# A change to a kernel

A Trainium2 kernel in raw Bass. Each change is traced through the code before it is run; then its result is given, and at the end why.

## The inputs

From the reference program:

~~~python
D_MODEL = 1024
BATCH = 1
SEQ = 256
DEPTH = 2
A_HEAD_DIM = 64
A_HEADS = D_MODEL // A_HEAD_DIM
DILATED_PAIRS = ((128, 1), (512, 4), (2048, 16))
DBLK = 128
MLA_HEADS = D_MODEL // 64
Q_RANK = 3 * D_MODEL // 8
KV_RANK = D_MODEL // 4
NOPE_DIM = 64
ROPE_DIM = 32
QK_DIM = NOPE_DIM + ROPE_DIM
V_DIM = 64
QBLK = 128
ROPE_THETA = 10000.0
N_EXPERTS = 64
N_GROUPS = 8
TOPK_GROUPS = 4
TOP_K = 6
EXPERT_DIM = D_MODEL // 4
SHARED_DIM = D_MODEL // 4
ROUTED_SCALE = 2.5
EXPERT_BLOCK = 256
NORM_EPS = 1e-6
kernel_name = 'yoco_dilated_mla_moe_adaln_block'
_drawn_inputs = setup_inputs
def setup_inputs(seed: int = 0) -> dict:
    key = jax.random.key(seed)
    ks = jax.random.split(key, 40)
    ctr = [0]
    def nxt():
        ctr[0] += 1
        return ks[ctr[0] - 1]
    f32 = jnp.float32
    D = D_MODEL
    n_a, n_b = _layer_split()
    def w(shape, fan_in, scale=1.0):
        return jax.random.normal(nxt(), shape, f32) * (scale * fan_in ** -0.5)
    def gain(shape):
        return 1.0 + 0.05 * jax.random.normal(nxt(), shape, f32)
    def small(shape, s):
        return s * jax.random.normal(nxt(), shape, f32)
    x = jax.random.normal(nxt(), (BATCH, SEQ, D), f32)
    c = jax.random.normal(nxt(), (BATCH, D), f32)
    pos = (jnp.arange(SEQ, dtype=jnp.int32)[None, :]
           + jax.random.randint(nxt(), (BATCH, 1), 0, 64, dtype=jnp.int32))
    return {
        'x': x, 'c': c, 'pos': pos,
        'ada_w': w((DEPTH, D, 6 * D), D, 0.5),
        'ada_b': small((DEPTH, 6 * D), 0.05),
        'norm1_g': gain((DEPTH, D)),
        'norm2_g': gain((DEPTH, D)),
        'a_w_qkv': w((n_a, D, 3 * A_HEADS * A_HEAD_DIM), D),
        'a_q_norm': gain((n_a, A_HEAD_DIM)),
        'a_k_norm': gain((n_a, A_HEAD_DIM)),
        'a_w_o': w((n_a, A_HEADS * A_HEAD_DIM, D), A_HEADS * A_HEAD_DIM),
        'kv_ada_w': w((D, 2 * D), D, 0.5),
        'kv_ada_b': small((2 * D,), 0.05),
        'kv_norm_g': gain((D,)),
        'kv_w_down': w((D, KV_RANK + ROPE_DIM), D),
        'kv_latent_norm': gain((KV_RANK,)),
        'kv_w_uk': w((KV_RANK, MLA_HEADS * NOPE_DIM), KV_RANK),
        'kv_w_uv': w((KV_RANK, MLA_HEADS * V_DIM), KV_RANK),
        'kv_k_norm': gain((QK_DIM,)),
        'b_w_dq': w((n_b, D, Q_RANK), D),
        'b_q_latent_norm': gain((n_b, Q_RANK)),
        'b_w_uq': w((n_b, Q_RANK, MLA_HEADS * QK_DIM), Q_RANK),
        'b_q_norm': gain((n_b, QK_DIM)),
        'b_w_o': w((n_b, MLA_HEADS * V_DIM, D), MLA_HEADS * V_DIM),
        'moe_w_router': w((DEPTH, D, N_EXPERTS), D),
        'moe_router_bias': small((DEPTH, N_EXPERTS), 0.01),
        'moe_w_gate_up': w((DEPTH, N_EXPERTS, D, 2 * EXPERT_DIM), D),
        'moe_w_down': w((DEPTH, N_EXPERTS, EXPERT_DIM, D), EXPERT_DIM),
        'moe_shared_gate_up': w((DEPTH, D, 2 * SHARED_DIM), D),
        'moe_shared_down': w((DEPTH, SHARED_DIM, D), SHARED_DIM),
    }
def setup_inputs(seed=0):
    import zlib
    import numpy as np
    out = dict(_drawn_inputs(seed))
    spreads = {}
    factors = {'kv_norm_g': 4.284,
     'kv_latent_norm': 3.358,
     'kv_k_norm': 5.584,
     'b_q_latent_norm': 4.97,
     'b_q_norm': 7.57}
    for name, (base, spread) in spreads.items():
        noise = np.random.default_rng([zlib.crc32(name.encode()), seed]).standard_normal(out[name].shape)
        drawn = base * np.exp(spread * noise) if base else spread * noise
        out[name] = __import__('jax').numpy.asarray(drawn.astype(out[name].dtype))
    for name, factor in factors.items():
        out[name] = (out[name] * factor).astype(out[name].dtype)
    return out
~~~

## The kernel

This version passes the check below. Parts that the changes do not touch are left out, as marked.

~~~python
import itertools
from contextlib import ExitStack
import numpy as np
import concourse.bass as bass
from concourse import mybir
P = 128
F32 = mybir.dt.float32
F32R = mybir.dt.float32r
I32 = mybir.dt.int32
ALU = mybir.AluOpType
ACT = mybir.ActivationFunctionType
AX_X = mybir.AxisListType.X
# ... lines 13 to 43 left out
PASSES, PARTS, RANK_OF = [], [], []
# ... lines 45 to 76 left out
NP = len(PASSES)
# ... lines 78 to 81 left out
PASS_OF = {j: p for p in range(NP) for j in positions(p)}
def weight_items(p):
    js = positions(p)
    if WHOLE_FROM <= p < NP - 1:
# ... lines 86 to 98 left out
def reading_order():
    turns = []
    for p in range(NP):
# ... lines 102 to 113 left out
def assign_units():
    turn_of = {turn: i for i, turn in enumerate(reading_order())}
    def turn_read(item):
        kind, j, half = item
# ... lines 118 to 126 left out
    for p in range(2, NP):
        loads.append([item for item in weight_items(p) if item not in unit] + ([SHARED] if p == SHARED_DOWN - 1 else []))
        for item in loads[-1]:
# ... lines 130 to 133 left out
            elif WHOLE_FROM <= p < NP - 1:
# ... lines 135 to 186 left out
def build(nc: bass.Bass, t: dict, out: bass.AP):
    with ExitStack() as ctx:
        sems = {}
        def sem(name):
            if name not in sems:
                sems[name] = ctx.enter_context(nc.semaphore(name))
            return sems[name]
        def sb(name, shape, dt=F32, scope=ctx):
            return scope.enter_context(nc.sbuf_tensor(name, shape, dt))
        bank = [ctx.enter_context(nc.psum_tensor(f"bank{i}", [P, 512], F32)) for i in range(8)]
# ... lines 197 to 448 left out
        squares = qT[:, 8:16, :].rearrange("p k n -> p (k n)").rearrange("p (i d) -> p i d", i=4)
# ... lines 450 to 463 left out
        GU_BANK = [{1: 2, 2: 4}.get(p, 5) for p in range(NP)]
# ... lines 465 to 471 left out
        def _(sp):
# ... lines 473 to 530 left out
            for l in range(2):
# ... lines 532 to 586 left out
                else:
                    sp.wait_ge(sem("x_part"), 8)
                    gate_bias(1, 1)
                    fixed_loads(1, EARLY_UNITS[5:6])
                    sp.wait_ge(sem("row_sb"), PART_ROW + 1)
                    router_load(1)
                    fixed_loads(1, EARLY_UNITS[1:2])
                    load_chunks(order[done:done + 2])
                    sp.wait_ge(sem("ada_4_used"), KT - ADA_4_PE)
                    fixed_loads(1, EARLY_UNITS[7:8])
                    load_chunks(order[done + 2:done + 5])
                    done += 5
                    sp.wait_ge(sem("qk_ss"), 1)
                    wo_last_load(1)
                    for j, i in enumerate((2, 3, 4, 6)):
                        sp.wait_ge(sem("uq_ps"), j + 1)
                        fixed_loads(1, EARLY_UNITS[i:i + 1])
                    sp.wait_ge(sem("ada_sums"), SUMS_TURN[4])
                    fixed_loads(1, EARLY_UNITS[0:1])
                    load_chunks(order[done:cut[l]])
                    done = cut[l]
                sp.wait_ge(sem("x_part"), 8 * l + 4)
                if l == 0:
                    sp.wait_ge(sem("ada_sums"), SUMS_TURN[3])
                else:
                    sp.wait_ge(sem("gate_ps"), 8)
                fixed_loads(l, LATE_UNITS)
                fixed_loads(l, LAST_UNITS)
                sp.wait_ge(sem("order"), l + 1)
                for items in LOADS:
                    index = {j: sp.value_load(tab_i[0:1, j:j + 1], min_val=0, max_val=E - 1)
                             for j in sorted({j for _, j, _ in items if j != "shared"})}
                    for item in items:
                        if items is LOADS[-1] and item[0] == "dn":
                            last_down(l, item, index[item[1]], 0)
                        else:
                            unit_load(l, item, index.get(item[1]))
                    if items is LOADS[-1]:
                        for item in items:
                            if item[0] == "dn":
                                last_down(l, item, index[item[1]], 1)
                def ada_4_load(k):
                    u = ADA_4_UNIT[k]
                    wait_read(sp, 0, USERS[u][-1])
                    sp.dma_start(ada_4[k].rearrange("p (a n) -> p a n", a=1),
                                 t["ada_w"][1].rearrange("(p k) n -> p k n", k=KT)[:, k:k + 1, ADA:2 * ADA])\
                      .then_inc(sem(f"unit_in{u}"), 16)
                def unit_ring_load(name):
                    wait_read(sp, 0, USERS[unit_of_ring[ring_of(number[name])]][-1])
                    load_chunks([name])
                if l == 0:
                    for k in range(ADA_4_PE):
                        ada_4_load(k)
                    sp.wait_ge(sem("gu_done0"), 2 * (NP - 2))
                    load_chunks([("kvd", 1, 0)])
                    unit_ring_load(("kvd", 1, 1))
                    ada_4_load(3)
                    unit_ring_load(("dq", 1, 0))
                    unit_ring_load(("dq", 1, 1))
                    for k in range(4, 7):
                        ada_4_load(k)
                sp.wait_ge(sem("table"), l + 1)
                sp.wait_ge(sem(f"gu_done{l}"), 2 * NP)
                sp.wait_ge(sem(f"down_done{l}"), 2 * NP)
                trips = sp.value_load(tab_i[0:1, ITEMS:ITEMS + 1], min_val=NP, max_val=NP + OVER // 2)
                with sp.If(trips > NP):
                    with sp.Fori(NP, trips) as p:
                        sp.wait_ge(sem(f"gu_done{l}"), 2 * p)
                        sp.wait_ge(sem(f"down_done{l}"), 2 * p)
                        for u in range(2):
                            e = sp.value_load(tab_i[0:1, bass.ds(2 * p + (E + u - 2 * NP), 1)], min_val=0, max_val=E - 1)
                            sp.dma_start(w_gu_0[u][:, :, :], gu_src[l](e)).then_inc(sem(f"over_in{l}"), 16)
                            sp.dma_start(w_dn_0[u], dn_src[l](e)).then_inc(sem(f"over_in{l}"), 16)
                if l == 0:
                    sp.wait_ge(sem("routed"), 4)
                    load_chunks([("uk", 1, 0)])
                    ada_4_load(7)
                    for j, u in enumerate(UQ_UNIT):
                        sp.dma_start(uq_w[j], by_rows(t["b_w_uq"][0])[:, :, j * QW:(j + 1) * QW])\
                          .then_inc(sem(f"unit_in{u}"), 16)
                    done += RING
            for half in range(2):
                c = slice(half * 512, (half + 1) * 512)
                sp.wait_ge(sem("x_part"), 13 + half)
                sp.wait_ge(sem("x_act"), 1 + half)
                sp.dma_start(out[0].rearrange("(t p) d -> p t d", p=P)[:, :, c], x[:, :, c]).then_inc(sem("stored"), 16)
            sp.wait_ge(sem("stored"), 32)
        @block.tensor
        def _(pe):
            def use(name):
                i = number[name]
                pe.wait_ge(sem(f"chunk_in{ring_of(i)}"), 16 * (i // RING + 1))
                return slot(name)
            def used(name, ins):
                ins.then_inc(sem(f"chunk_used{ring_of(number[name])}"), 1)
            def mm(o, a, b, first, last):
                return nc.tensor.matmul(o, a, b, start=first, stop=last)
            def tr(o, a, rows=P):
                return nc.tensor.transpose(o, a, const("ident")[0:rows, 0:rows])
            def fill(n, w=None, b=5):
                w = cst if w is None else w
                for _ in range(n):
                    mm(bank[b][:, 0:N], w[:, 0:P], w[:, 0:N], True, True)
            def ada_4_steps():
                for k in range(ADA_4_PE):
                    wait_between(pe, ADA_4_UNIT[k])
                    for q in range(4):
                        last = mm(bank[7][32 * q:32 * q + 1, :], csilu[:, k:k + 1], ada_4[k][:, q * 512:(q + 1) * 512],
                                  k == 0, k == ADA_4_PE - 1)
                last.then_inc(sem("ada_sums"), 1)
            def norm_transposes(n):
                if n == 2:
                    ada_4_steps()
                if n != 3:
                    fill(1)
                for j in range(4):
                    if j % 2 == 0:
                        pe.wait_ge(sem("xn_ready"), 2 * n + 1 + j // 2)
                    for kk in range(2):
                        for ti in range(NT):
                            k = 2 * j + kk
                            last = tr(bank[j][:, kk * N + ti * P:kk * N + (ti + 1) * P], xn[:, ti, k * P:(k + 1) * P])
                    last.then_inc(sem("xT_ps"), 1)
            def ada_columns(g, b=7):
                pe.wait_ge(sem("row_sb"), ROW_TURN[g] + 1)
                for m in range(4):
                    last = mm(bank[b][:, m:m + 13:4], row_of[g][:, m * P:(m + 1) * P], const("quarters"), True, True)
                last.then_inc(sem("ada_ps"), 1)
            def ada_sums(g):
                pe.wait_ge(sem("mod_sb"), ADA_TURN[g])
                pe.wait_ge(sem("gate_sb"), GATES_BY[g])
                if g == 4:
                    pe.wait_ge(sem("ada_4_used"), KT - ADA_4_PE)
                else:
                    freed(pe, ("ada", g, KT - 1))
                if g in ADA_IN_WO:
                    pe.wait_ge(sem("x_part"), 8 * ADA_IN_WO.index(g) + 1)
                sums = ada_4[ADA_4_ACC] if g == 4 else acc
                for q in range(4):
                    last = mm(bank[7][32 * q:32 * q + 1, :], const("ones")[:, 0:1], sums[:, q * 512:(q + 1) * 512], True, True)
                last.then_inc(sem("ada_sums"), 1)
            def ada_steps(g, k0, k1):
                for k in range(k0, k1):
                    w = use(("ada", g, k))
                    for q in range(4):
                        last = mm(bank[7][32 * q:32 * q + 1, :], csilu[:, k:k + 1], w[:, 0, q * 512:(q + 1) * 512], k == 0,
                                  k == KT - 1)
                    used(("ada", g, k), last)
            def gate_half(n, half, b=7):
                g = GATE_GROUP[n]
                q = 2 * (n % 2) + half
                if n != 1:
                    pe.wait_ge(sem("mod_sb"), ADA_TURN[g] + 1)
                if n != 1 and b == 7:
                    pe.wait_ge(sem("gate_sb"), 2 * n + half)
                mm(bank[b][:, :], const("quarters")[:, q:q + 1].broadcast_to([P, P]), row_of[g][:, :], True, True)\
                    .then_inc(sem("gate_ps"), 1)
            def moe_modulation():
                freed(pe, ("ada", 5, KT - 1))
                for m in range(KT):
                    last = mm(bank[5][:, m:m + 1], acc[:, m * P:(m + 1) * P], const("ones")[:, 0:1], True, True)
                last.then_inc(sem("ada_ps"), 1)
                pe.wait_ge(sem("x_part"), 9)
                for half, b in enumerate((7, 6)):
                    mm(bank[b][:, :], const("ones"), acc[:, D + half * 512:D + (half + 1) * 512], True, True)\
                        .then_inc(sem("gate_ps"), 1)
            def attention(l, q_of, k_of):
                heads, pairs = H * l, H // 2 * l
                def scores(g):
                    if g >= 2:
# ... lines 757 to 846 left out
            def experts(l):
# ... lines 848 to 890 left out
                def gather_pair(p):
                    pe.wait_ge(sem(f"sel_ready{l}"), p - (NP - NP // 2 - 1))
# ... lines 893 to 913 left out
                def scatter(count, first=False, stop=False):
                    for half in range(2):
                        pe.wait_ge(sem(f"y_act{l}"), 2 * count + half)
                        pe.wait_ge(sem(f"y_dve{l}"), 2 * count + half)
                        for ti in range(NT):
# ... lines 919 to 924 left out
                            if stop:
                                last.then_inc(sem("routed"), 1)
# ... lines 927 to 936 left out
                def down(p):
# ... lines 938 to 940 left out
                    if p == NP - 1:
# ... lines 942 to 951 left out
                    for half in range(2):
                        if half == 1 and 2 <= p < NP - 2:
# ... lines 954 to 1030 left out
                for p in range(2, NP):
# ... lines 1032 to 1037 left out
                    elif p == NP - 1:
# ... lines 1039 to 1042 left out
                    if p == NP - 1:
                        gate_up(p, (1,))
                    middle(p)
                    if p < NP - 2:
# ... lines 1047 to 1055 left out
                trips = pe.value_load(tab_i[0:1, ITEMS:ITEMS + 1], min_val=NP, max_val=NP + OVER // 2)
                with pe.If(trips > NP):
                    with pe.Fori(NP, trips) as p:
# ... lines 1059 to 1062 left out
                        pe.wait_ge(sem(f"over_in{l}"), 64 * p - 64 * (NP - 1))
# ... lines 1064 to 1069 left out
                        weights_transposed(p - (NP - NP // 2 - 1), 0)
# ... lines 1071 to 1197 left out
                pe.wait_ge(sem("hT_act"), 3 + j)
                down_half("kvd", j, hkvT, 4, KVR + ROPE)
            pe.wait_ge(sem("row_sb"), PART_ROW + 1)
            pe.wait_ge(sem("hT_dve"), 10)
            pe.wait_ge(sem("hT_act"), 6)
            down_half("dq", 0, hT, 6, QR)
            pe.wait_ge(sem("lat_n"), 1)
            for kk in range(2):
                for ti in range(NT):
                    last = tr(bank[0][:, kk * N + ti * P:kk * N + (ti + 1) * P], lat_kv[:, ti, kk * P:(kk + 1) * P])
            last.then_inc(sem("latT_ps"), 1)
            down_half("dq", 1, hT, 6, QR)
            pe.wait_ge(sem("latT_sb"), 1)
            w_uk = use(("uk", 1, 0))
            up_row(lat_kvT, w_uk, 2, 512, 0, (4, 5))
            pe.wait_ge(sem("lat_n"), 2)
            for kk in range(3):
                for ti in range(NT):
                    last = tr(bank[1 + kk // 2][:, (kk % 2) * N + ti * P:(kk % 2) * N + (ti + 1) * P],
                              lat_q[:, ti, kk * P:(kk + 1) * P])
            last.then_inc(sem("latT_ps"), 1)
            used(("uk", 1, 0), up_row(lat_kvT, w_uk, 2, 512, 1, (6, 7)))
            pe.wait_ge(sem("latT_sb"), 2)
            for j in range(4):
                if j >= 2:
                    pe.wait_ge(sem("up_act"), 2 * j - 2)
                wait_between(pe, UQ_UNIT[j])
                for ti in range(NT):
                    last = up_row(lat_qT, uq_w[j], 3, QW, ti, (2 * (j % 2) + ti,))
                last.then_inc(sem("uq_ps"), 1)
            pe.wait_ge(sem("qk_norm"), 1)
            w_uv = use(("uv", 1, 0))
            for ti in range(NT):
                last = up_row(lat_kvT, w_uv, 2, 512, ti, (4 + 2 * ti, 5 + 2 * ti))
            used(("uv", 1, 0), last)
            pe.wait_ge(sem("up_act"), 8)
            MT_BANK = ((0, 2), (1, 3), (0, 2), (1, 3), (0, 2), (1, 3), (4, 5), (6, 3))
            for g in range(8):
                pe.wait_ge(sem("qk_norm"), g // 2 + 2)
                if g == 6:
                    pe.wait_ge(sem("up_dve"), 2)
                for side, (src, b) in enumerate(zip((q_sb, k_sb), MT_BANK[g])):
                    if g >= 2:
                        pe.wait_ge(sem("mT_act" if side == 0 else "mT_dve"), g - 1)
                    for hh_ in range(2):
                        for ti in range(NT):
                            last = tr(bank[b][0:QK, hh_ * N + ti * P:hh_ * N + (ti + 1) * P],
                                      src[:, ti, 2 * g + hh_, :])
                    last.then_inc(sem("mT_ps"), 1)
                if g == 2:
                    pe.wait_ge(sem("up_act"), 10)
                    ada_sums(4)
                if g == 5:
                    ada_columns(4)
            pe.wait_ge(sem("mT_act"), 6)
            pe.wait_ge(sem("mT_dve"), 6)
            attention(1, lambda h: qT[0:QK, h, :], lambda h: kT[0:QK, h, :])
            norm_transposes(3)
            experts(1)
        @block.scalar
        def _(act):
            A = ["act", 0, act]
            def after(name):
                freed(act, name)
            def copy(o, i, **kw):
                return nc.scalar.activation(o, i, ACT.Copy, **kw)
            act.dma_start(c_col[:, :], t["c"].rearrange("b (p k) -> p (b k)", p=P))\
               .then_inc(sem("c_in"), 16)
            act.dma_start(cst[:, 0:NCONST_A], t["consts"][:, 0:NCONST_A]).then_inc(sem("const_in"), 16)
            for dst, src in ROWS_A:
                act.dma_start(dst, src).then_inc(sem("rows_in"), 16)
            act.wait_ge(sem("c_in"), 16)
            nc.scalar.activation(csilu[:, :], c_col[:, :], ACT.Silu).then_inc(sem("csilu"), 1)
            def norm_root(n):
                if n == 0:
                    act.wait_ge(sem("x_in"), 16)
                    act.wait_ge(sem("const_in"), 16)
                    for ti in range(NT):
                        link(A, nc.scalar.activation(hT[:, 0:D // N, :].rearrange("p k n -> p (k n)"), x[:, ti, :], ACT.Square,
                                                     accum_out=small[:, ti:ti + 1]))
                elif n == 2:
                    for half in range(2):
                        for ti in range(NT):
                            act.wait_ge(sem("x_part"), 4 * n - 3 + 2 * half + ti)
                            nc.scalar.activation(squares[:, 2 * ti + half, :], x[:, ti, half * 512:(half + 1) * 512], ACT.Square,
                                                 accum_out=part_sums[:, ti, half:half + 1]).then_inc(sem("sq_part"), 1)
                else:
                    for c in range(4):
                        act.wait_ge(sem("x_part"), 4 * n - 3 + c)
                        for ti in range(NT):
                            last = nc.scalar.activation(squares[:, c, ti * N:(ti + 1) * N], x[:, ti, c * N:(c + 1) * N], ACT.Square,
                                                        accum_out=part_sums[:, ti, c:c + 1])
                        last.then_inc(sem("sq_part"), 1)
                if n:
                    act.wait_ge(sem("x_ss"), n)
                nc.scalar.activation(small[:, 2:4], small[:, 0:2], ACT.Sqrt, bias=eps_c, scale=1.0 / D)\
                    .then_inc(sem("x_rt"), 1)
            norm_root(0)
            def root_table(l):
                nc.scalar.activation(small[:, 30 + l:31 + l], eps_c, ACT.Sqrt)
            def ada_rows(g):
                if g in SUMS_TURN:
                    act.wait_ge(sem("ada_sums"), SUMS_TURN[g])
                if g == 6:
                    after(("ada", g, KT - 1))
                copy(row_of[g][:, :], bank[7][:, :]).then_inc(sem("row_sb"), 1)
            def norm(n, outs):
                norm_root(n)
                if n != 2:
                    nc.scalar.activation(small[:, 34:35], eps_c, ACT.Sigmoid)
                act.wait_ge(sem("amp"), AMP_TURN[n])
                for a, s0, dst in outs:
                    for j in (1, 3):
                        act.wait_ge(sem("xT_ps"), 4 * n + j + 1)
                        for kk in range(2):
                            k = 2 * j + kk
                            last = nc.scalar.activation(dst[:, k, :], bank[j][:, kk * N:(kk + 1) * N], ACT.Identity,
                                                        bias=mod[:, s0 + k:s0 + k + 1], scale=amp[:, a, k:k + 1])
                        last.then_inc(sem("hT_act"), 1)
            def attention(l):
                heads, pairs = H * l, H // 2 * l
                def exponentials(g):
                    if g < H // 2:
                        for h in (2 * g, 2 * g + 1):
                            act.wait_ge(sem("s_ready"), heads + h + 1)
                            if h >= 4:
                                act.wait_ge(sem("pT_ps"), heads + h - 3)
                            for ti, (c0, c1) in enumerate(((0, P), (P, SC))):
                                last = nc.scalar.activation(p_sb[:, h % 4, c0:c1], s_sb[:, h % 4, c0:c1], ACT.Exp,
                                                            bias=nmax[:, h, ti:ti + 1], accum_out=lsum[:, h, ti:ti + 1])
                            last.then_inc(sem("p_ready"), 1)
                def turned(g):
                    if 2 <= g < H // 2 + 2:
                        if g >= 4:
                            act.wait_ge(sem("o_ps"), pairs + g - 3)
                        for h in (2 * g - 4, 2 * g - 3):
                            act.wait_ge(sem("pT_ps"), heads + h + 1)
                            copy(pT_sb[:, h % 4, :], bank[4 + h % 2][:, 0:SC]).then_inc(sem("pT_sb"), 1)
                def output(g):
                    if g >= 3:
                        act.wait_ge(sem("o_ps"), pairs + g - 2)
                        copy(hT[:, g - 3, :], bank[6][:, 0:N]).then_inc(sem("o_sb"), 1)
                for g in range(H // 2 + 3):
                    if l == 0 and g == 7:
                        ada_rows(6)
                    if l == 1 and g == 2:
                        for half in range(2):
                            act.wait_ge(sem("gate_ps"), 4 + half + 1)
                            copy(gate[:, 0, half * 512:(half + 1) * 512], bank[6 + half][:, :]).then_inc(sem("gate_sb"), 1)
                    turned(g)
                    output(g)
                    exponentials(g)
                root_table(l)
            def experts(l):
                act.wait_ge(sem("logits"), l + 1)
                nc.scalar.activation(score[:, :, :].rearrange("p t e -> p (t e)"), bank[4][:, 0:NT * E], ACT.Sigmoid)\
                    .then_inc(sem("score"), 1)
                for j in range(4):
                    act.wait_ge(sem("h_ps"), 4 * l + j + 1)
                    copy(interleaved(h_hi, j), in_order(bank[j])).then_inc(sem("h_act"), 1)
                def gathered(i, half, banks=(4, 7)):
                    act.wait_ge(sem(f"gath_done{l}"), 2 * i + half + 1)
                    for b in (1, 0):
                        k = 4 * half + 2 * b
                        last = copy(xg[l][i % 2][:, k:k + 2, :].rearrange("p k c -> p (k c)"), bank[banks[b]][:, :])
                        if b == 1 and half == 0 and i == 0:
                            last.then_inc(sem(f"y_act{l}"), 1)
                    last.then_inc(sem(f"xg_ready{l}"), 1)
                def silu(p, b):
                    act.wait_ge(sem(f"gu_done{l}"), 2 * p + 2)
                    nc.scalar.activation(sg[:, :], bank[b][:, 0:FE], ACT.Silu).then_inc(sem(f"silu_done{l}"), 1)
                def y_high(p):
                    for half in range(2):
                        c = slice(half * 512, (half + 1) * 512)
                        act.wait_ge(sem(f"y_gated{l}"), 2 * p + 1 + half)
                        copy(y_hi[:, c], bank[6 + half][:, :]).then_inc(sem(f"y_act{l}"), 1)
                after(("sgu", l, 0))
                nc.scalar.activation(sh_g[:, :, :].rearrange("p f n -> p (f n)"), bank[6][:, :], ACT.Silu)\
                    .then_inc(sem("sh_g"), 1)
                gathered(0, 0)
                gathered(0, 1, (2, 3))
                silu(0, GU_BANK[0])
                act.wait_ge(sem(f"hh_ready{l}"), 1)
                silu(1, GU_BANK[1])
                for p in range(NP):
                    if p >= 2:
                        silu(p, GU_BANK[p])
                    if p == 0:
                        y_high(0)
                        gathered(1, 0, (4, 2))
                    elif p == 1:
                        gathered(1, 1, (4, 3))
                    elif p < NP - 2:
                        gathered(p // 2 + 1, p % 2)
                    if p:
                        y_high(p)
                act.wait_ge(sem("table"), l + 1)
                trips = act.value_load(tab_i[0:1, ITEMS:ITEMS + 1], min_val=NP, max_val=NP + OVER // 2)
                with act.If(trips > NP):
                    with act.Fori(NP, trips) as p:
                        act.wait_ge(sem(f"gath_done{l}"), p + 1)
                        for b, k in ((7, 4), (4, 0)):
                            last = copy(xg[l][0][:, k:k + 4, 0:P], bank[b][:, :].rearrange("p (k c) -> p k c", c=P))
                        last.then_inc(sem(f"xg_ready{l}"), 1)
                        silu(p, 5)
                        y_high(p)
                if l == 1:
                    for half in range(2):
                        act.wait_ge(sem("routed"), 4 * l + 2 * half + 2)
                        c = slice(half * 512, (half + 1) * 512)
                        copy(x[:, 1, c], bank[2 + half][:, :]).then_inc(sem("x_act"), 1)
            act.wait_ge(sem("ada_0_used"), 1)
            copy(ada_row[:, :], bank[7][:, :]).then_inc(sem("row_sb"), 1)
            for c in range(12):
                if c == 8:
                    ada_rows(1)
                    act.wait_ge(sem("angles"), 1)
                    for a in range(2):
                        last = nc.scalar.activation(sincos[:, a, :, :], ang[:, 2 + a, :, :], ACT.Sin)
                    last.then_inc(sem("sines"), 1)
                if c < 8:
                    act.wait_ge(sem("qkv_ps"), c + 1)
                    if c >= 2:
                        act.wait_ge(sem("ssq"), c - 1)
                    nc.scalar.activation(sq[:, c % 2, :], bank[QKV_BANK[c % 5]][:, :], ACT.Square).then_inc(sem("sq"), 1)
                    act.wait_ge(sem("ssq"), c + 1)
                    nc.scalar.activation(srt[:, c, :], ssq[:, c, :], ACT.Sqrt, bias=eps_c, scale=1.0 / HD)\
                        .then_inc(sem("srt"), 1)
                if c >= 4:
                    b = c - 4
                    act.wait_ge(sem("qkT_ps"), b + 1)
                    src = bank[4 + b % 2][:, :]
                    if b < 4:
                        copy(qT[:, 2 * b:2 * b + 2, :].rearrange("p k n -> p (k n)"), src, scale=qk_gain[:, 0:1])\
                            .then_inc(sem("qkT_sb"), 1)
                    else:
                        copy(kT[:, 2 * b - 8:2 * b - 6, :].rearrange("p k n -> p (k n)"), src).then_inc(sem("qkT_sb"), 1)
            ada_rows(2)
            attention(0)
            norm(1, ((1, 24, hT),))
            experts(0)
            root_table(2)
            norm(2, ((4, 96, hkvT), (2, 48, hT)))
            act.wait_ge(sem("ada_sums"), PART_SUMS)
            copy(ada_row[:, :], bank[7][:, :]).then_inc(sem("row_sb"), 1)
            after(("kvd", 1, 1))
            for ti in range(NT):
                nc.scalar.activation(junk[:, 512 + ti * ROPE:512 + (ti + 1) * ROPE], bank[4 + ti][:, KVR:KVR + ROPE], ACT.Square,
                                     accum_out=small[:, 12 + ti:13 + ti])
                link(A, nc.scalar.activation(junk[:, 0:KVR], bank[4 + ti][:, 0:KVR], ACT.Square, accum_out=small[:, 8 + ti:9 + ti]))
            nc.scalar.activation(small[:, 14:16], small[:, 8:10], ACT.Sqrt, bias=eps_c, scale=1.0 / KVR)\
                .then_inc(sem("lat_rt"), 1)
            act.wait_ge(sem("latT_ps"), 1)
            for kk in range(2):
                last = copy(lat_kvT[:, kk, :], bank[0][:, kk * N:(kk + 1) * N], scale=col("kv_latent_norm", kk))
            last.then_inc(sem("latT_sb"), 1)
            after(("dq", 1, 1))
            for ti in range(NT):
                link(A, nc.scalar.activation(junk[:, 0:QR], bank[6 + ti][:, 0:QR], ACT.Square, accum_out=small[:, 10 + ti:11 + ti]))
            nc.scalar.activation(small[:, 16:18], small[:, 10:12], ACT.Sqrt, bias=eps_c, scale=1.0 / QR)\
                .then_inc(sem("lat_rt"), 1)
            act.wait_ge(sem("latT_ps"), 2)
            for kk in range(3):
                last = copy(lat_qT[:, kk, :], bank[1 + kk // 2][:, (kk % 2) * N:(kk % 2 + 1) * N],
                            scale=col("b_q_latent_norm", kk))
            last.then_inc(sem("latT_sb"), 1)
            for ti in range(NT):
                if ti == 1:
                    after(("uk", 1, 0))
                for half in range(2):
                    last = nc.scalar.activation(xn[:, ti, half * 512:(half + 1) * 512], bank[4 + 2 * ti + half][:, :], ACT.Square)
                last.then_inc(sem("qk_sq"), 1)
            def qk_root(n):
                act.wait_ge(sem("qk_ss"), n + 1)
                r = slice(0, 32) if n == 0 else slice(8 * n - 8, 8 * n)
                nc.scalar.activation(hs_row(3 if n == 0 else 2)[:, r], hs_row(1 if n == 0 else 0)[:, r], ACT.Sqrt, bias=eps_c,
                                     scale=1.0 / QK).then_inc(sem("qk_rt"), 1)
            qk_root(0)
            act.wait_ge(sem("ada_4_used"), 4)
            for j in range(4):
                act.wait_ge(sem("uq_ps"), j + 1)
                heads = slice(4 * j, 4 * j + 4)
                for ti in range(NT):
                    copy(q_sb[:, ti, heads, :], bank[2 * (j % 2) + ti][:, 0:QW].rearrange("p (h d) -> p h d", d=QK))\
                        .then_inc(sem("up_act"), 1)
                if j:
                    qk_root(j)
                act.wait_ge(sem("up_act"), 2 * j + 2)
                nc.scalar.activation(junk[:, 0:2 * QW].rearrange("p (t h d) -> p t h d", t=NT, d=QK), q_sb[:, :, heads, :],
                                     ACT.Square).then_inc(sem("qk_sq"), 1)
            qk_root(4)
            after(("uv", 1, 0))
            for ti in range(NT):
                copy(v_sb[:, ti, 512:1024], bank[4 + 2 * ti + 1][:, :]).then_inc(sem("up_act"), 1)
            for g in range(8):
                act.wait_ge(sem("mT_ps"), 2 * g + 1)
                copy(qT[0:QK, 2 * g:2 * g + 2, :].rearrange("p k n -> p (k n)"), bank[(0, 1, 0, 1, 0, 1, 4, 6)[g]][0:QK, :], scale=qk_gain[0:QK, 1:2])\
                    .then_inc(sem("mT_act"), 1)
            attention(1)
            norm(3, ((3, 72, hT),))
            experts(1)
        @block.vector
        def _(dve):
            V = ["dve", 0, dve]
            v = nc.vector
            def after(name):
                freed(dve, name)
            def flat(a):
                return a.rearrange("p a b -> p (a b)")
            v.memset(gate_all[:, 0, 0:N], 0.0).then_inc(sem("bank_zero"), 1)
            v.memset(bank[7][:, :], 0.0).then_inc(sem("bank_zero"), 1)
            def modulation(g, a=None, s0=None, gain=None, b=7):
                bias = col("kv_ada_b", 0, 16) if g == 6 else col("ada_b", 16 * g, 16)
                dve.wait_ge(sem("ada_ps"), ADA_TURN[g] + 1)
                v.tensor_tensor(mod[:, 16 * g:16 * g + 16], bank[b][:, 0:16], bias, ALU.add).then_inc(sem("mod_sb"), 1)
                dve.wait_ge(sem("mod_sb"), ADA_TURN[g] + 1)
                if a is not None:
                    v.scalar_tensor_tensor(out=amp[:, a, :], in0=mod[:, s0:s0 + 8], scalar=1.0, in1=gain, op0=ALU.add,
                                           op1=ALU.mult).then_inc(sem("amp"), 1)
            def gate_half(n, half, b=7):
                dve.wait_ge(sem("gate_in"), 16 * min(2 * (n // 2 + 1), 3))
                dve.wait_ge(sem("gate_ps"), 2 * n + half + 1)
                gh = gate[:, n % 2, half * 512:(half + 1) * 512]
                v.tensor_tensor(gh, bank[b][:, :], gh, ALU.add).then_inc(sem("gate_sb"), 1)
            def ada_step(g, k):
# ... lines 1523 to 1548 left out
                    dve.wait_ge(sem("sq_part"), 4 * n)
# ... lines 1550 to 1583 left out
            def attention(l):
# ... lines 1585 to 1624 left out
                for c in range(4):
# ... lines 1626 to 1635 left out
                    v.tensor_tensor(xs, xs, gj, ALU.add).then_inc(sem("x_part"), 1)
            def experts(l):
# ... lines 1638 to 1723 left out
                v.tensor_scalar(tab_i[:, ITEMS:ITEMS + 1], bank[1][0:1, 132:133], 0.5, NP + 0.25, ALU.mult, ALU.add)
# ... lines 1725 to 1765 left out
                for p in range(NP):
# ... lines 1767 to 1771 left out
                    if p % 2 == 0:
                        weigh(p // 2)
                        if p + 2 < NP:
# ... lines 1775 to 1793 left out
                trips = dve.value_load(tab_i[0:1, ITEMS:ITEMS + 1], min_val=NP, max_val=NP + OVER // 2)
                with dve.If(trips > NP):
                    with dve.Fori(NP, trips) as p:
                        def of_pair(table):
                            return table[:, :, bass.ds(2 * p + (E - 2 * NP), 2)].unsqueeze(3).broadcast_to([P, NT, 2, C])
# ... lines 1799 to 1807 left out
                for half in range(2):
                    for ti in range(NT if l == 0 else 1):
                        dve.wait_ge(sem("routed"), 4 * l + 2 * half + ti + 1)
                        c = slice(half * 512, (half + 1) * 512)
                        v.tensor_copy(x[:, ti, c], bank[2 * ti + half][:, :]).then_inc(sem("x_part"), 1)
# ... lines 1813 to 2015 left out
~~~

## The check

Each version is built for the chip and then run in the instruction-level simulator with its race detector on. The run must end, and the outputs must be finite and agree with the reference within bounds. A version can fail by a data race, a semaphore race, a deadlock, NaN or inf, wrong values, a read of memory that it has not written, or a refusal by the build. The simulator fills memory that was never written with NaN and refuses most reads of bytes that still belong to an earlier tile.

## Change 1, to the kernel above

~~~diff
--- before.py
+++ after.py
@@ -1278,8 +1278,8 @@
                 elif n == 2:
                     for half in range(2):
                         for ti in range(NT):
-                            act.wait_ge(sem("x_part"), 4 * n - 3 + 2 * half + ti)
-                            nc.scalar.activation(squares[:, 2 * ti + half, :], x[:, ti, half * 512:(half + 1) * 512], ACT.Square,
+                            act.wait_ge(sem("routed"), 2 * half + ti + 1)
+                            nc.scalar.activation(squares[:, 2 * ti + half, :], bank[2 * ti + half][:, :], ACT.Square,
                                                  accum_out=part_sums[:, ti, half:half + 1]).then_inc(sem("sq_part"), 1)
                 else:
                     for c in range(4):
@@ -1389,6 +1389,8 @@
                         gathered(1, 1, (4, 3))
                     elif p < NP - 2:
                         gathered(p // 2 + 1, p % 2)
+                    if l == 0 and p == NP - 1:
+                        root_table(2)
                     if p:
                         y_high(p)
                 act.wait_ge(sem("table"), l + 1)
@@ -1401,6 +1403,8 @@
                         last.then_inc(sem(f"xg_ready{l}"), 1)
                         silu(p, 5)
                         y_high(p)
+                        if l == 0:
+                            root_table(2)
                 if l == 1:
                     for half in range(2):
                         act.wait_ge(sem("routed"), 4 * l + 2 * half + 2)
@@ -1436,7 +1440,6 @@
             attention(0)
             norm(1, ((1, 24, hT),))
             experts(0)
-            root_table(2)
             norm(2, ((4, 96, hkvT), (2, 48, hT)))
             act.wait_ge(sem("ada_sums"), PART_SUMS)
             copy(ada_row[:, :], bank[7][:, :]).then_inc(sem("row_sb"), 1)
~~~

### Trace

1. The diff, hunk by hunk.
- Hunk 1, `norm_root`, branch `n == 2`, ScalarE: the wait moves from `x_part` at `4 * n - 3 + 2 * half + ti` to `routed` at `2 * half + ti + 1`. The Square now reads PSUM `bank[2 * ti + half]` instead of SBUF `x[:, ti, ...]`. The outputs `squares`, `part_sums` and the increment of `sq_part` stay.
- Hunk 2, `experts`: `root_table(2)` is added at `l == 0, p == NP - 1`, before `y_high(p)`. It writes `small[:, 32:33]`.
- Hunk 3: `root_table(2)` is added at the end of each overflow `Fori` trip for `l == 0`, writing the same column.
- Hunk 4: `root_table(2)` after `experts(0)` is removed.

2. Counts in hunk 1. The trips (half, ti) = (0,0), (0,1), (1,0), (1,1) used to wait `x_part` >= 5, 6, 7, 8. They now wait `routed` >= 1, 2, 3, 4 and read banks 0, 2, 1, 3. The producer is TensorE's `scatter`: `if stop: last.then_inc(sem("routed"), 1)`, inside loops over `half`, then `ti`. The matmul lines there are left out. VectorE's printed consumer uses the same pairing for l = 0: `dve.wait_ge(sem("routed"), 4 * l + 2 * half + ti + 1)`, then `bank[2 * ti + half]`. The sync queue waits for `routed` >= 4 in layer 0, which agrees with four increments. The increment sits on the matmul, so the ScalarE read follows TensorE's write, and all four counts are reachable.

3. Is the operand legal and the value right? `bank[i]` is `[P, 512]` fp32, the same shape as the old slice of `x`, and ScalarE may read PSUM. VectorE fills `x[:, ti, c]` with a plain `tensor_copy` of the same bank, so the sums of squares equal the old ones. The values do not change.

4. Who else touches those banks at that time? VectorE, at the end of `experts(0)`:
`v.tensor_copy(x[:, ti, c], bank[2 * ti + half][:, :]).then_inc(sem("x_part"), 1)`.
At `routed` = 1, VectorE reads bank 0 and ScalarE reads bank 0. At 2 both read bank 2, at 3 both read bank 1, and at 4 both read bank 3. Each read covers all 128 partitions, so all four quadrants.

5. Does anything order the two reads? On ScalarE the instructions before the first Square are `silu`, `y_high` and the `table` wait. They wait on `gu_done0`, `y_gated0` and `table`, none of which is raised by the copy. The old `x_part` wait was the one that placed each Square after the matching copy, and it is gone. In the other direction, VectorE's loop waits only on `routed`; its `sq_part` wait comes in the norm code, not between `routed` and the copy. Both engines are released by the same increment. The Trainium skill, "PSUM — Partial Sum Buffer", states that two different engines on one bank and quadrant at once collide, that a ScalarE read against a VectorE read counts, and that the colliding readers mostly get wrong data. This is raw Bass, so the semaphores written are the only guard. The pair is unordered on every schedule, first on bank 0.

6. Contrast with layer 1. There ScalarE copies `bank[2 + half]` while VectorE loops over `range(NT if l == 0 else 1)` and reads banks 0 and 1. The two engines use separate banks, a split the new code does not keep.

7. Can TensorE overwrite banks 0 to 3 before the Squares finish? `norm_transposes(2)` writes `bank[j]` after `pe.wait_ge(sem("xn_ready"), ...)`. `xn` needs the root from `x_rt`, which follows `x_ss`, which follows VectorE's `sq_part` wait. The VectorE lines linking these are left out. `ada_4_steps` writes bank 7 and `fill` writes bank 5, so neither touches the banks read here.

8. Is the write to `squares` now earlier than another user? It aliases `qT[:, 8:16, :]` and now starts at `routed` = 1 instead of after the first copy. Other aliases of those bytes are left out.

9. Hunks 2 to 4. `root_table(2)` is a Sqrt of `eps_c` into `small[:, 32:33]`, with no wait and no increment, so removing it drops no wait. No printed line reads that column. Its neighbours are `silu(NP - 1)`, writing `sg`, and `y_high`, a Copy writing `y_hi`, with no shared bytes. If `trips > NP`, the write in the `Fori` repeats the write from hunk 2 with no semaphore tied to it. That depends on the routing and is only a possible fault.

10. Weighing. The unordered ScalarE and VectorE reads of one PSUM bank (step 5) occur on every schedule, at the end of layer 0's experts. The repeated write of `small[:, 32:33]` would come earlier but needs overflow trips, and it is a race as well. No count deadlocks and no operand is refused. The main doubt is whether the detector flags a read against a read in one bank. The forecast is a data race as a PSUM bank conflict on bank 0.

Verdict before the run: it fails with a data race (chance of passing: 22 in 100).

### Result

The version failed with a data race.

~~~text
PsumBankConflict: PSUM bank conflict (core 0): DVE READ(bank0) and the earlier Activation READ(bank0) both use PSUM bank 0, partitions 0-31, and nothing orders them: the earlier instruction is Activation instruction #228 and engine DVE is only synchronized with Activation instructions through #227.
Prior Instruction I-9372 : ACT Activation wait:S[routed]>=1 out=[dt.float32@qT_set+2048:[[4096, 128], [1, 512]], dt.float32@small_set+40:[[64, 128], [1, 1]]] in=[dt.float32@bank0_set:[[512, 128], [1, 512]], 0, 1, 0] func=ActivationFunctionType.Square  update:S[sq_part]++1
Current Instruction I-10956 : DVE TensorCopy wait:S[routed]>=1 out=[dt.float32@x_set:[[2048, 128], [1, 512]]] in=[dt.float32@bank0_set:[[512, 128], [1, 512]]]  update:S[x_part]++1
~~~

## Trying a fix

Step 5 found it: ACT #228, the `bank0` Square, and the DVE TensorCopy both wait only `routed` >= 1. One read must follow the other; the old `x_part` counts 5 to 8 supply that for banks 0, 2, 1, 3, while Square still reads PSUM.

~~~diff
--- before.py
+++ after.py
@@ -1279,5 +1279,5 @@
                     for half in range(2):
                         for ti in range(NT):
-                            act.wait_ge(sem("routed"), 2 * half + ti + 1)
+                            act.wait_ge(sem("x_part"), 4 * n - 3 + 2 * half + ti)
                             nc.scalar.activation(squares[:, 2 * ti + half, :], bank[2 * ti + half][:, :], ACT.Square,
                                                  accum_out=part_sums[:, ti, half:half + 1]).then_inc(sem("sq_part"), 1)
~~~

Each Square now follows the VectorE copy of its own bank, and that copy follows `routed`, so TensorE's write is ordered too. While a Square reads one bank, the next copy reads another. No count is new. The remaining risks are a left-out writer of banks 0 to 3 and the repeated `root_table(2)`, whose writes are likely ordered through `silu_done` and `y_gated`. Both look small. Chance of passing: 90 in 100.

The patched version passed the check.

The run confirms that the `x_part` wait puts each Square behind the copy of its own bank, which cures the fault; the patched version was not run on a chip. The Square still reads PSUM, but its start at `routed` and its independence from the copy are given up. The passage on `silu_done` and `y_gated` rests on left-out lines, and the run does not show whether overflow trips occurred. Hunks 2 to 4 were not tested alone.

## Why change 1 failed

The deciding rule comes from the Trainium skill, "PSUM — Partial Sum Buffer": two engines may not use one bank and quadrant at once, read against read included. In the kernel at the top, these Squares stayed off the banks and read the SBUF copy in `x` after their `x_part` wait. A chip can be harmed when the two reads overlap: the page reports `PSUM_COLLISION`, status 1004, and mostly wrong data for colliding readers.

The trace in hindsight. The forecast was right, and step 5 decided it. The result settles step 10's doubt: the detector does flag a read against a read, on bank 0 as forecast. Steps 2, 7 and 8 rested partly on left-out lines; the message bears out step 2's pairing of count 1 with bank 0. Step 9's possible second fault, the repeated write of `small[:, 32:33]`, was not reported in either run. The patched version keeps both added calls of `root_table(2)` and passed, but whether the run took a trip with `trips > NP` is not shown, so that point stays open. Step 10 goes too far in calling that write a race outright: no printed line shows one, and the two writes have the waits of `silu` and `y_high` between them.

To carry over. When a raw Bass change moves a ScalarE or VectorE read from an SBUF copy back to the PSUM bank it was copied from, list the other engines that read or write that bank in the same quadrants and check that semaphores order their accesses; two readers released by the same producer count, with nothing else between them, can collide.
